# Multi-layer network with conditioned norms, recurrent and attention mixers, and feed-forward blocks

A Trainium2 kernel in Tile, and a series of changes to it. Each change is traced through the code, then its result is given.

Projections go through `gemm` or `gemm_t`; `gemm` loads weights in chunks of at most two 128-row blocks, splits each into a high and a low F32R part on ScalarE and VectorE, and adds three TensorE products per block in a PSUM bank. `norm_row` scales a 128-row tile into `xn` and stores a closure, `turn`, in `self.pending`; `turn` transposes `xn` and writes the columns of `hh` and `hl` that the next projection reads. `gemm` calls `run_pending` between chunks, so the transposes of one row tile fall among the matmuls of another. Modulation vectors for later layers come from `ada_one` generators, which `tick` advances between weight chunks. Tile derives the waits from the accesses in traced order and gives out slots per tag, while `issue_after` adds queue order only.

## The inputs

The reference program's inputs, by name, type and shape:

~~~text
x: float32 [1, 256, 1024]
c: float32 [1, 1024]
ctx: float32 [1, 256, 1024]
c_ctx: float32 [1024]
w_ada: float32 [2, 1024, 6144]
b_ada: float32 [2, 6144]
w_in: float32 [2, 1024, 2304]
w_four: float32 [2, 256, 256]
q_norm: float32 [2, 64]
k_norm: float32 [2, 64]
hg_lb_logits: float32 [2, 2, 256]
hg_norm: float32 [2, 64]
w_out: float32 [2, 1024, 1024]
w_gate: float32 [2, 1024, 2816]
w_up: float32 [2, 1024, 2816]
w_down: float32 [2, 2816, 1024]
final_norm: float32 [1024]
c_2: float32 [1, 1024]
ada_w_2: float32 [2, 1024, 6144]
ada_b_2: float32 [2, 6144]
norm_mix_2: float32 [2, 1024]
norm_ffn_2: float32 [2, 1024]
ffn_w_in_2: float32 [2, 1024, 5632]
ffn_w_out_2: float32 [2, 2816, 1024]
a_w_in_2: float32 [1, 1024, 1536]
a_w_out_2: float32 [1, 1024, 1024]
a_sink_2: float32 [1, 16]
b_w_in_2: float32 [1, 1024, 2304]
b_w_out_2: float32 [1, 512, 1024]
final_norm_2: float32 [1024]
~~~

## The kernel

This version passes the check below. Parts that the changes do not touch are left out, as marked.

~~~python
import math
from contextlib import ExitStack
import numpy as np
import concourse.bacc as bacc
import concourse.bass as bass
import concourse.tile as tile
from concourse import mybir
from concourse.bass_utils import run_bass_kernel_spmd
from concourse.masks import make_identity
F32 = mybir.dt.float32
F32R = mybir.dt.float32r
U32 = mybir.dt.uint32
AF = mybir.ActivationFunctionType
ALU = mybir.AluOpType
AX = mybir.AxisListType
PSUM = bass.MemoryType.PSUM
P = 128
D = 1024
KT = D // P
SEQ = 256
D_FF = 2816
PROJ_W = 2304
EPS = 1e-6
FAR = 2.0**60
LEVELS = (1, 2, 4, 8, 16, 32)
A_SLOPES = [2.0 ** (-8.0 * i / 16) for i in range(1, 17)]
B_SLOPES = [2.0 ** (-8.0 * i / 24) for i in range(1, 25)]
def f32(v):
    return float(np.float32(v))
def shape_constants():
# ... lines 31 to 51 left out
    s_, t_ = t[:, None], m[None]
    for i, b in enumerate(LEVELS):
        mask[:, i] = (s_ // (2 * b) == t_ // (2 * b)) & (s_ // b != t_ // b)
    mask[:, 6] = s_ == t_
    dist = np.abs(n[:, None] - n[None])
    d_a = np.where(dist <= 128, dist, FAR)
    pos = np.arange(SEQ)
    tok = pos // 64 + 4 * ((pos // 16) % 4) + 16 * (pos % 16)
    dist = np.abs(tok[:, None] - tok[None])
    d_b1 = np.where(dist <= 64, dist, FAR)
    d4 = np.where(tok[:P, None] % 4 == tok[None, :P] % 4, dist[:P, :P], FAR)
    d16 = np.where(tok[:P, None] % 16 == tok[None, :P] % 16, dist[:P, :P], FAR)
    d_b23 = np.concatenate([d4, d16], 1)
    f = lambda a: np.ascontiguousarray(a, np.float32)
    return {
        "k_rope": f(np.stack([cos, sin], 1)),
        "k_dft": f(dft),
        "k_bd": f(bd),
        "k_mask": np.ascontiguousarray(mask),
        "k_dist": f(np.concatenate([d_a, d_b1], 1)),
        "k_dist2": f(d_b23),
    }
class Net:
    def __init__(self, ctx, tc, A, out, taps=None, stop=None):
        self.tc, self.nc, self.A, self.out = tc, tc.nc, A, out
        self.taps, self.stop = taps or {}, stop
        self.uid = 0
        self.tail = 2
        self.pbufs = 2
        self.act_share, self.ev_share, self.lag = 2, 2, 3
        self.nfirst = 3
        self.more, self.odd = None, 0
        self.pending, self.pend_at = None, 2
        self.long_tail, self.head = 3, 3
        self.guards = []
        self.side_jobs()
        self.flip = 0
        pool = lambda name, bufs, **kw: ctx.enter_context(tc.tile_pool(name=name, bufs=bufs, **kw))
        self.cp = pool("const", 1)
        self.wp = pool("weights", 2)
        self.sp = pool("small", 2)
        self.gps = [pool("gates_a", 1), None]
        self.ps = pool("psum", 2, space=PSUM)
    def t(self, pool, shape, dt, tag, bufs=None):
        self.uid += 1
        kw = {} if bufs is None else {"bufs": bufs}
        return pool.tile(list(shape), dt, tag=tag, name=f"{tag}_{self.uid}", **kw)
    def mm_bank(self):
        return self.t(self.ps, [P, 512], F32, "mm", bufs=4)
    def tr_bank(self):
        return self.t(self.ps, [P, 512], F32, "tr", bufs=2)
    def ac_bank(self):
        return self.t(self.ps, [P, 512], F32, "ac", bufs=1)
    def qk_bank(self):
        return self.t(self.ps, [P, 512], F32, "qk", bufs=1)
    def copy(self, out, in_):
        self.flip ^= 1
        if self.flip:
            self.nc.scalar.copy(out, in_)
        else:
            self.nc.vector.tensor_copy(out, in_)
    def split(self, hi, lo, src):
        self.nc.scalar.copy(hi, src)
        return self.nc.vector.tensor_sub(lo, src, hi.bitcast(F32)).ins
    def mm3(self, out, lh, ll, rh, rl, start, stop):
        mm = self.nc.tensor.matmul
        mm(out, lh, rh, start=start, stop=False)
        mm(out, lh, rl, start=False, stop=False)
        mm(out, ll, rh, start=False, stop=stop)
    def tap(self, name, ap):
        if name in self.taps:
            self.nc.sync.dma_start(out=self.taps[name], in_=ap)
    def setup(self):
# ... lines 125 to 128 left out
        nc.vector.memset(self.ones, 1.0)
        self.mhalf = self.t(cp, [P, 16], F32, "mhalf")
        nc.vector.memset(self.mhalf, -0.5)
        self.cs = self.t(cp, [P, 24], F32, "cs")
        self.bcol = self.t(cp, [P, 6, KT], F32, "bcol")
        with self.tc.tile_pool(name="rows", bufs=1) as rp:
            rows = self.t(rp, [64, P], F32, "rows")
            cols = lambda a: a.rearrange("(k p) -> k p", p=P)
            for i, s in ((0, A["c"][0]), (1, A["c_ctx"]), (2, A["b_ada"][0])):
                n = s.shape[0] // P
# ... lines 139 to 154 left out
    def setup_late(self):
        nc, A = self.nc, self.A
        self.gcol = self.t(self.cp, [P, 32], F32, "gcol")
        with self.tc.tile_pool(name="rows2", bufs=1) as rp:
            rows = self.t(rp, [40, P], F32, "rows2")
            nc.sync.dma_start(out=rows[:8], in_=A["c_2"][0].rearrange("(k p) -> k p", p=P))
            for i, n in enumerate(("norm_mix_2", "norm_ffn_2")):
                nc.sync.dma_start(
                    out=rows[8 + 16 * i : 24 + 16 * i],
# ... lines 164 to 169 left out
    def load(self, pool, name, shape, src, dt=F32):
        tl = self.t(pool, shape, dt, name, bufs=1)
        self.nc.sync.dma_start(out=tl, in_=src)
        return tl
    def col_out(self, kind, ps, dest):
        if kind == "sc":
            self.nc.vector.tensor_scalar_add(dest, ps, 1.0)
        else:
            self.nc.vector.tensor_copy(dest, ps)
# ... lines 179 to 233 left out
    def ada_one(self, pool, w, b, j, pairs):
        nc = self.nc
        kind = ("sh", "sc", "g")[j % 3]
        dests = [self.mod_dest(m, j, pool if c == 1 else None) for m, c in pairs]
        accs = [self.t(pool, [P, D], F32, "acc", bufs=2) for _ in pairs]
        brow = self.t(pool, [1, D], F32, "brow", bufs=1)
        nc.sync.dma_start(out=brow, in_=b[j * D : j * D + D].unsqueeze(0))
        for k in range(KT):
            raw = self.t(pool, [P, D], F32, "adaw", bufs=3)
            nc.sync.dma_start(out=raw, in_=w[k * P : k * P + P, j * D : j * D + D])
            for acc, (_, c) in zip(accs, pairs):
                s = self.cs[:, c * 8 + k : c * 8 + k + 1]
                with self.tc.issue_after(self.anchor):
                    if k == 0:
                        nc.vector.tensor_scalar_mul(acc, raw, s)
                    else:
                        nc.vector.scalar_tensor_tensor(
                            acc, raw, s, acc, op0=ALU.mult, op1=ALU.add
                        )
                if k > 0:
                    yield
        for acc, dest in zip(accs, dests):
            nc.vector.tensor_add(acc[0:1], acc[0:1], brow)
            if kind == "g":
                for h in range(2):
                    ps = self.ac_bank()
                    s = slice(h * 512, h * 512 + 512)
                    nc.tensor.matmul(ps, self.ones, acc[:, s], start=True, stop=True)
                    nc.scalar.copy(dest[:, s], ps)
            else:
                junk = self.t(pool, [P, P], F32, "colj", bufs=1)
                cols = self.t(pool, [P, KT], F32, "cols", bufs=2)
                for h in range(2):
                    ps = self.ac_bank()
                    for i in range(4):
                        k = 4 * h + i
                        nc.tensor.transpose(
                            ps[:, i * P : i * P + P], acc[:, k * P : k * P + P], self.ident
                        )
                    for i in range(4):
                        k = 4 * h + i
                        nc.scalar.activation(
                            junk, ps[:, i * P : i * P + P], AF.Copy, accum_out=cols[:, k : k + 1]
                        )
                self.col_out(kind, cols, dest)
    def side_jobs(self, jobs=(), rate=0.0):
        self.jobs, self.rate, self.due = list(jobs), rate, 0.0
    def tick(self, all_=False):
        self.due += self.rate
        while self.jobs and (all_ or self.due >= 1.0):
            self.due -= 1.0
            if next(self.jobs[0], "end") == "end":
                self.jobs.pop(0)
    def mod_tiles(self, name, gates=True):
        cols = self.t(self.cp, [P, 4, KT], F32, f"cols_{name}")
        return cols, [None, None], gates
    def gate(self, mods, i, pool=None):
        mods[1][i] = self.t(pool or self.gps[i], [P, D], F32, "gate", bufs=1 if pool else 2)
    def mod_dest(self, mods, j, pool=None):
        cols, g, _ = mods
        if j % 3 == 2:
            self.gate(mods, j // 3, pool)
            return g[j // 3]
        return cols[:, 2 * (j // 3) + j % 3]
    def fold_gain(self, mods, i, gi):
        self.nc.vector.tensor_mul(
            mods[0][:, 2 * i + 1], mods[0][:, 2 * i + 1], self.gcol[:, gi * 8 : gi * 8 + 8]
        )
    def rstd(self, ss, n, width, tag):
        nc = self.nc
        r = self.t(self.sp, [P, n], F32, tag)
        nc.vector.tensor_scalar(r, ss, 1.0 / width, EPS, op0=ALU.mult, op1=ALU.add)
        nc.gpsimd.tensor_tensor(r, r, self.mhalf[:, :n], op=ALU.pow)
        return r
    def row_rstd(self, x, junk):
        nc = self.nc
        ss = self.t(self.sp, [P, 2], F32, "ss")
        for h in range(2):
            hs = slice(h * 512, h * 512 + 512)
            nc.scalar.activation(
                junk[:, hs], x[:, hs], AF.Square, scale=1 / 32, accum_out=ss[:, h : h + 1]
            )
        r = self.t(self.sp, [P, 1], F32, "rstd")
        nc.vector.tensor_scalar(r, ss[:, 0:1], ss[:, 1:2], EPS, op0=ALU.add, op1=ALU.add)
        nc.gpsimd.tensor_tensor(r, r, self.mhalf[:, :1], op=ALU.pow)
        return r
    def norm_t(self, pool, res, pair, sh, sc, hT, col0, permute=False):
        nc = self.nc
        hh, hl = hT
        xns = []
        for tt in pair:
            xn = self.t(pool, [P, D], F32, "xn", bufs=2)
            r = self.row_rstd(res[:, tt], xn)
            for h in range(2):
                hs = slice(h * 512, h * 512 + 512)
                nc.vector.tensor_scalar_mul(xn[:, hs], res[:, tt, hs], r)
            xns.append(xn)
        cs = slice(col0, col0 + 256)
        for k in range(0, KT, 2):
            ps = self.tr_bank().rearrange("p (k t) -> p k t", k=2)
            for i in range(2):
                for tt in range(2):
                    nc.tensor.transpose(
                        ps[:, i, tt * P : tt * P + P],
                        xns[tt][:, (k + i) * P : (k + i) * P + P],
                        self.ident,
                    )
            y = self.t(pool, [P, 2, 256], F32, "ynorm", bufs=2)
            for i in range(2):
                src, dst = ps[:, i], y[:, i]
                if permute:
                    src = src.rearrange("p (c b a) -> p c b a", a=4, b=4)
                    dst = dst.rearrange("p (a b c) -> p c b a", a=4, b=4)
                a, b = sc[:, k + i : k + i + 1], sh[:, k + i : k + i + 1]
                if i == 0:
                    nc.vector.tensor_scalar(dst, src, a, b, op0=ALU.mult, op1=ALU.add)
                else:
                    nc.scalar.activation(dst, src, AF.Identity, scale=a, bias=b)
            self.split(hh[:, k : k + 2, cs], hl[:, k : k + 2, cs], y)
    def norm_row(self, res, tt, sh, sc, hT, permute=False, gain=None):
        nc, pool = self.nc, self.more
        hh, hl = hT
        x = res[:, tt]
        xn = self.t(pool, [P, D], F32, "xn", bufs=2)
        halves = [slice(0, 512), slice(512, D)]
        ss = self.t(self.sp, [P, 4], F32, "ss")
        for h, hs in enumerate(halves):
            for i in range(1 if gain is None else 2):
                if i == 1:
                    nc.vector.tensor_mul(x[:, hs], x[:, hs], gain[:, hs])
                nc.scalar.activation(
                    xn[:, hs], x[:, hs], AF.Square, scale=1 / 32,
                    accum_out=ss[:, 2 * i + h : 2 * i + h + 1],
                )
        r = self.t(self.sp, [P, 2], F32, "rstd")
        add = dict(op0=ALU.add, op1=ALU.add)
        nc.vector.tensor_scalar(r[:, :1], ss[:, 0:1], ss[:, 1:2], EPS, **add)
        if gain is not None:
            nc.vector.tensor_scalar(
                r[:, 1:], r[:, :1], EPS, ss[:, 2:3], op0=ALU.mult, op1=ALU.add
            )
            nc.vector.tensor_add(r[:, 1:], r[:, 1:], ss[:, 3:4])
        nr = 1 if gain is None else 2
        nc.gpsimd.tensor_tensor(r[:, :nr], r[:, :nr], self.mhalf[:, :nr], op=ALU.pow)
        rn = r[:, nr - 1 : nr]
        a = nc.vector.tensor_scalar_mul(xn[:, halves[0]], x[:, halves[0]], rn)
        b = nc.scalar.mul(xn[:, halves[1]], x[:, halves[1]], rn)
        if tt == 1:
            n = self.head if not permute else 2
            self.guards = [None] * n + [(a.ins, b.ins)] * 4
        if gain is not None:
            nc.scalar.mul(x, x, r[:, :1])
        def turn():
            for k in range(0, KT, 4):
                ps = self.tr_bank().rearrange("p (k t) -> p k t", k=4)
                for i in range(4):
                    nc.tensor.transpose(ps[:, i], xn[:, (k + i) * P : (k + i) * P + P], self.ident)
                for j in (0, 2):
                    y = self.t(pool, [P, 2, P], F32, "ynorm", bufs=2)
                    for i in range(2):
                        kk = k + j + i
                        src, dst = ps[:, j + i], y[:, i]
                        if permute:
                            src = src.rearrange("p (c b a) -> p c b a", a=4, b=4)
                            dst = dst.rearrange("p (a b c) -> p c b a", a=4, b=4)
                        a, b = sc[:, kk : kk + 1], sh[:, kk : kk + 1]
                        if i == 0:
                            nc.vector.tensor_scalar(dst, src, a, b, op0=ALU.mult, op1=ALU.add)
                        else:
                            nc.scalar.activation(dst, src, AF.Identity, scale=a, bias=b)
                    ks = slice(k + j, k + j + 2)
                    if permute:
                        v = lambda m: m[:, ks].rearrange("p k (ab c) -> p k ab c", c=16)[
                            :, :, :, 8 * tt : 8 * tt + 8
                        ]
                        self.split(v(hh), v(hl), y.rearrange("p k (ab c) -> p k ab c", c=8))
                    else:
                        ts = slice(tt * P, tt * P + P)
                        self.split(hh[:, ks, ts], hl[:, ks, ts], y)
        self.run_pending()
        self.pending = turn
        if permute and tt == 1:
            self.run_pending()
    def norm_first(self, pool, srcs, sh, sc, hT):
        nc = self.nc
        xT = self.t(pool, [P, KT, 4, P], F32, "xT")
        for tt in range(4):
            x = self.t(pool, [P, D], F32, "x0", bufs=2)
            nc.sync.dma_start(out=x, in_=srcs[tt // 2][(tt % 2) * P : (tt % 2) * P + P])
            xn = self.t(pool, [P, D], F32, "xn", bufs=2)
            r = self.row_rstd(x, xn)
            nc.vector.tensor_scalar_mul(xn, x, r)
            for k0 in range(0, KT, 4):
                ps = self.tr_bank()
                for k in range(4):
                    nc.tensor.transpose(
                        ps[:, k * P : k * P + P],
                        xn[:, (k0 + k) * P : (k0 + k) * P + P],
                        self.ident,
                    )
                self.copy(xT[:, k0 : k0 + 4, tt], ps.rearrange("p (k t) -> p k t", k=4))
        yield
        hh, hl = hT
        for k in range(KT):
            y = self.t(pool, [P, 4, P], F32, "ynorm", bufs=3)
            for s in range(2):
                a, b = sc[s][:, k : k + 1], sh[s][:, k : k + 1]
                nc.vector.tensor_scalar(
                    y[:, 2 * s : 2 * s + 2], xT[:, k, 2 * s : 2 * s + 2], a, b,
                    op0=ALU.mult, op1=ALU.add,
                )
            self.split(hh[:, k], hl[:, k], y.rearrange("p t q -> p (t q)"))
    def weights(self, w, k0, kn, n0, nw):
        nc = self.nc
        raw = self.t(self.wp, [P, kn, nw], F32, "raw", bufs=3)
        if callable(w):
            for k in range(kn):
                w(raw[:, k], (k0 + k) * P)
        else:
            nc.sync.dma_start(
                out=raw,
                in_=w[k0 * P : (k0 + kn) * P, n0 : n0 + nw].rearrange("(k p) n -> p k n", p=P),
            )
        pool = self.wp
        if self.more is not None:
            self.odd ^= 1
            if self.odd:
                pool = self.more
        hi = self.t(pool, [P, kn, nw], F32R, "whi", bufs=3)
        lo = self.t(pool, [P, kn, nw], F32R, "wlo", bufs=3)
        guard = self.guards.pop(0) if self.guards else None
        with ExitStack() as es:
            for ins in guard or ():
                es.enter_context(self.tc.issue_after(ins))
            self.anchor = self.split(hi, lo, raw)
        return hi, lo
    def more_weights(self, name=None):
        if self.more is not None:
            self.more_pool.__exit__(None, None, None)
            self.more = None
        if name is not None:
            self.more_pool = self.tc.tile_pool(name=name, bufs=3, side="right")
            self.more, self.odd = self.more_pool.__enter__(), 0
    def run_pending(self):
        if self.pending is not None:
            f, self.pending = self.pending, None
            f()
    def gemm(self, xT, ktiles, w, w0, n0, nw, toks, bank=None, widths=None, after=None):
        xh, xl = xT
        acc = [(bank or self.mm_bank)() for _ in toks]
        kn = len(ktiles)
        chunks = [(c0, min(2, kn - c0)) for c0 in range(0, kn, 2)]
        ws = {}
        def chunk(ti, c):
            c0, cn = chunks[c]
            if c not in ws:
                ws[c] = self.weights(w, w0 + c0, cn, n0, nw)
            hi, lo = ws[c]
            ts = slice(toks[ti], toks[ti] + P)
            n = nw if widths is None else widths[ti]
            for k in range(cn):
                kk = ktiles[c0 + k]
                self.mm3(
                    acc[ti][:, :n],
                    xh[:, kk, ts],
                    xl[:, kk, ts],
                    hi[:, k, :n],
                    lo[:, k, :n],
                    start=c0 + k == 0,
                    stop=c0 + k == kn - 1,
                )
        n, nt = len(chunks), len(toks)
        long = self.more is not None and nt == 2
        tail = min(n, self.long_tail if long else self.tail)
        head = 0
        if self.pending is not None:
            if long and n > 2:
                head = min(self.head, n - tail)
            else:
                self.run_pending()
        for ti in range(nt if head else 0):
            for c in range(head):
                chunk(ti, c)
                if ti == 0:
                    self.tick()
                if c + 1 == self.pend_at:
                    self.run_pending()
            self.run_pending()
        for c in range(head, n - tail):
            for ti in range(nt):
                chunk(ti, c)
            self.tick()
        for ti in range(nt):
            for c in range(n - tail, n):
                if c == n - 1 and ti == nt - 1:
                    self.run_pending()
                chunk(ti, c)
            if after is not None:
                after(ti, acc[ti])
        for _ in range(tail):
            self.tick()
        return acc
    def gemm_t(self, xT, w, n0, nb, first=False):
# ... lines 537 to 544 left out
        for c, ts in steps:
            if c not in ws:
                ws[c] = self.weights(w, 2 * c, 2, n0, nb * P)
                self.tick()
            hi, lo = ws[c]
            for f in range(nb):
                fs = slice(f * P, f * P + P)
                for k in range(2):
                    kk = 2 * c + k
                    self.mm3(
                        acc[f][:, ts], hi[:, k, fs], lo[:, k, fs], xh[:, kk, ts], xl[:, kk, ts],
                        start=kk == 0 and ts.start == 0, stop=kk == KT - 1,
                    )
        return acc
    def residual(self, x, gate, ps, n0, nw):
        nc = self.nc
        tmp = self.t(self.sp, [P, 512], F32, "rtmp")
        nc.vector.tensor_mul(tmp[:, :nw], ps[:, :nw], gate[:, n0 : n0 + nw])
        nc.vector.tensor_add(x[:, n0 : n0 + nw], x[:, n0 : n0 + nw], tmp[:, :nw])
    def out_proj(self, xT, nk, w, w0, toks, targets, gates, after=None):
        for n0 in (0, 512):
            def done(i, a, n0=n0):
                self.residual(targets[i], gates[i], a, n0, 512)
                if n0 and after is not None:
                    after(i)
            self.gemm(xT, range(nk), w, w0, n0, 512, toks, after=done)
# ... lines 571 to 633 left out
        def turn():
            ps_in, hs, ptile, done = todo.pop(0)
            ps = self.tr_bank()
            with self.tc.issue_after(self.last_scores):
                for i in range(4):
                    self.nc.tensor.transpose(
                        ps[:, i * P : i * P + P], ps_in[:, i * P : i * P + P], self.ident
                    )
            src = ps.rearrange("p (h k q) -> p h k q", h=per, k=nkt)
            if (hs.start // per) % self.ev_share == 0:
                self.nc.vector.tensor_copy(ptile[:, hs], src)
            else:
                self.nc.scalar.copy(ptile[:, hs], src)
            if done is not None:
                done()
# ... lines 649 to 652 left out
            def done(ptile=ptile, vs=vs, out=out, alt=alt):
                out(self.pv(ptile, vs, alt))
# ... lines 655 to 699 left out
    def pv(self, pt, vs, alt=False):
        bank = self.qk_bank() if alt else self.ac_bank()
        o = bank[:, :256].rearrange("p (k q) -> p k q", k=2)
        for i, v in enumerate(vs):
            for e in range(2):
                self.nc.tensor.matmul(
                    o[e * 64 : e * 64 + 64], v, pt[:, e::2, i], start=i == 0, stop=i == len(vs) - 1
                )
        return o
    def heads_out(self, o, mT, kt0, col0, permuted=None):
        mh, ml = mT
        if permuted is None:
            cs = slice(col0, col0 + P)
            self.split(mh[:, kt0 : kt0 + 2, cs], ml[:, kt0 : kt0 + 2, cs], o)
        else:
            for k in range(2):
                view = lambda m: m[:, kt0 + k].rearrange("p (c b a) -> p a b c", a=4, b=4)[
                    :, 2 * permuted : 2 * permuted + 2
                ]
                src = o[:, k].rearrange("p (a b c) -> p a b c", a=2, b=4)
                self.split(view(mh), view(ml), src)
# ... lines 721 to 759 left out
    def q_store(self, pool, qn, dst, nh):
        nc = self.nc
        for h0 in range(0, nh, 4):
            n = min(4, nh - h0)
            ps = self.t(self.ps, [P, 512], F32, "qk", bufs=1)
            for h in range(n):
                nc.tensor.transpose(
                    ps[:, h * P : h * P + P], qn[:, h0 + h].bitcast(F32), self.ident
                )
            self.copy(
                dst[:, h0 : h0 + n], ps[:, : n * P].rearrange("p (h t) -> p h t", h=n)
            )
    def k_store(self, pool, k, nk, dst):
        nc = self.nc
        kv = k.rearrange("p (h d) -> p h d", d=64)
        step = min(nk, 4 if nk == 4 else 3)
        for h0 in range(0, nk, step):
            kn = self.t(pool, [P, 2, step, P], F32R, "knat", bufs=1)
            src = kv[:, h0 : h0 + step].unsqueeze(2).to_broadcast([P, step, 2, 64])
            dv = lambda i: kn[:, i].rearrange("p h (e d) -> p h e d", e=2)
            self.split(dv(0), dv(1), src)
            for i in range(2):
                self.q_store(pool, kn[:, i], dst[:, i, h0 : h0 + step], step)
# ... lines 783 to 835 left out
    def hgrn_levels(self, pool, f, xy, q):
# ... lines 837 to 864 left out
        for i, b in enumerate(LEVELS):
            half = lambda a: a.rearrange("p s (n h b) -> p s n h b", h=2, b=b)
            if q is not None:
# ... lines 868 to 870 left out
                nc.scalar.copy(kv[:, :, 1], half(xy)[:, 3, :, 1])
                def rhs(hs, c, b=b):
                    base = xy[hs, 1, c * 64 : c * 64 + 64]
                    return bass.AP(
                        base.tensor,
                        base.offset,
                        [list(base.ap[0]), [2 * b, 32 // b], [256 + b, 2], [1, b]],
                    )
# ... lines 879 to 999 left out
    def mix1(self, hp, pool, l, hT, late=None):
# ... lines 1001 to 1006 left out
        with self.tc.tile_pool(name=f"rope{l}", bufs=1) as rt:
# ... lines 1008 to 1014 left out
        if late is not None:
            self.side_jobs(late(es.enter_context(self.tc.tile_pool(name="late", bufs=1))), 1.0)
# ... lines 1017 to 1037 left out
        with self.tc.tile_pool(name=f"hg{l}", bufs=2) as hg:
# ... lines 1039 to 1089 left out
        with self.tc.tile_pool(name=f"att{l}", bufs=2) as ap:
# ... lines 1091 to 1100 left out
                        def scores(h, dst, seq=seq, nk=nk, kv=kv, qt=qt):
                            q = qsT[seq][:, h, qt * P : qt * P + P]
                            for i in range(2):
                                nc.tensor.matmul(
                                    dst, q, ksT[:, i, kv, :nk], start=i == 0, stop=i == 1
                                )
                        def out(o, seq=seq, kv=kv, qt=qt):
                            self.heads_out(o, mT, 2 + 2 * kv, seq * 256 + qt * P)
# ... lines 1109 to 1114 left out
        return mT
    def halves(self, hp):
        return (
            self.t(hp, [P, KT, 512], F32R, "hh", bufs=1),
            self.t(hp, [P, KT, 512], F32R, "hl", bufs=1),
        )
    def q_split(self, pool, u, qsT, tok0):
        nc = self.nc
        uv = u.rearrange("p (h d) -> p h d", d=64)
        nh = uv.shape[1]
        qn = self.t(pool, [P, 8, P], F32R, "qnat", bufs=self.qbufs)[:, :nh]
        nc.scalar.mul(qn[:, :, :64], uv, -0.125)
        nc.vector.scalar_tensor_tensor(
            qn[:, :, 64:], uv, -0.125, qn[:, :, :64].bitcast(F32),
            op0=ALU.mult, op1=ALU.subtract,
        )
        self.q_store(pool, qn, qsT[:, :, tok0 : tok0 + P], nh)
    def diag(self, pool, slopes):
        nc = self.nc
        n = len(slopes)
        dh = self.t(pool, [P, n, P], F32R, "diagh", bufs=3)
        dl = self.t(pool, [P, n, P], F32R, "diagl", bufs=3)
        for i, s in enumerate(slopes):
            nc.scalar.mul(dh[:, i], self.ident, f32(s))
            nc.vector.scalar_tensor_tensor(
                dl[:, i], self.ident, f32(s), dh[:, i].bitcast(F32),
                op0=ALU.mult, op1=ALU.subtract,
            )
        return dh, dl
    def mix_a(self, pool, hT, mT):
# ... lines 1145 to 1164 left out
        with self.tc.tile_pool(name="atta", bufs=2) as ap:
            self.mix_a_heads(pool, ap, hT, mT, dist, ksT, qsT, v, nsk)
    def mix_a_heads(self, pool, ap, hT, mT, dist, ksT, qsT, v, nsk):
        nc, w, toks = self.nc, self.A["a_w_in_2"][0], [0, 128]
        dgs = {}
        def before(kv):
            if kv % 2 == 0:
                acc = self.gemm(hT, range(KT), w, 0, kv * 256, 512, toks)
                for i, a in enumerate(acc):
                    self.q_split(pool, a, qsT[:, 4 * kv : 4 * kv + 8], i * P)
            dgs[kv] = self.diag(ap, A_SLOPES[4 * kv : 4 * kv + 4])
        groups = []
        for kv in range(4):
            for qt in range(2):
                def scores(h, dst, kv=kv, qt=qt):
                    mm = nc.tensor.matmul
                    dh, dl = dgs[kv]
                    mm(dst, dh[:, h % 4], dist[:, qt], start=True, stop=False)
                    mm(dst, dl[:, h % 4], dist[:, qt], start=False, stop=False)
                    q = qsT[:, h, qt * P : qt * P + P]
                    for i in range(2):
                        mm(dst, q, ksT[:, i, kv], start=False, stop=i == 1)
                groups.append((
                    range(4 * kv, 4 * kv + 4),
                    scores,
                    [v[:, k, kv * 64 : kv * 64 + 64] for k in range(2)],
                    lambda o, kv=kv, qt=qt: self.heads_out(o, mT, 2 * kv, qt * P),
                    (lambda kv=kv: before(kv)) if qt == 0 else None,
                    qt == 1,
                ))
        self.attention(ap, groups, 2, 256, sink=nsk)
    def mix_b(self, pool, hT, mT):
        nc, A = self.nc, self.A
        w = A["b_w_in_2"][0]
        toks = [0, 128]
        raw = self.t(pool, [P, 2, 256], F32, "knat", bufs=1)
        nc.sync.dma_start(
            out=raw, in_=A["k_dist"].rearrange("(q p) (s n) -> s p q n", p=P, s=2)[1]
        )
        raw2 = self.t(pool, [P, 256], F32, "knat", bufs=1)
        nc.sync.dma_start(out=raw2, in_=A["k_dist2"])
        dist = self.t(pool, [P, 3, 256], F32R, "dist", bufs=1)
        nc.vector.tensor_copy(dist[:, :2], raw)
        nc.vector.tensor_copy(dist[:, 2], raw2)
        v = self.t(pool, [P, 2, 384], F32, "v", bufs=1)
        ksT = self.t(pool, [P, 2, 6, 256], F32R, "ksT", bufs=1)
        qsT = self.t(pool, [P, 24, 256], F32R, "qsT", bufs=1)
        acc = self.gemm(hT, range(KT), w, 0, 1536, 384, toks)
        for i, a in enumerate(acc):
            self.k_store(pool, a[:, :384], 6, ksT[:, :, :, i * P : i * P + P])
        acc = self.gemm(hT, range(KT), w, 0, 1920, 384, toks)
        for i, a in enumerate(acc):
            self.copy(v[:, i], a[:, :384])
        self.more_weights()
        with self.tc.tile_pool(name="attb", bufs=2) as ap:
            self.mix_b_heads(pool, ap, hT, mT, dist, ksT, qsT, v)
    def mix_b_heads(self, pool, ap, hT, mT, dist, ksT, qsT, v):
# ... lines 1222 to 1224 left out
        def before(kv):
            for gs in ((0, 2), (2, 3)):
                n = (gs[1] - gs[0]) * 256
                load = lambda dst, k: nc.sync.dma_start(
                    out=dst.rearrange("p (g c) -> p g c", c=256),
                    in_=wq[kv, k : k + P, gs[0] : gs[1]],
                )
                acc = self.gemm(hT, range(KT), load, 0, 0, n, toks)
                for i, a in enumerate(acc):
                    h0 = 12 * kv + 4 * gs[0]
                    self.q_split(pool, a[:, :n], qsT[:, h0 : h0 + n // 64], i * P)
# ... lines 1236 to 1239 left out
        for kv in range(2):
            for qt in range(2):
                qs = slice(qt * P, qt * P + P)
                def scores(h, dst, kv=kv, qt=qt, qs=qs):
# ... lines 1244 to 1248 left out
                    ]
                    for g, (o, db, ks) in enumerate(segs):
                        dh, dl = dgs[kv][g]
                        mm(o, dh[:, h % 4], db, start=True, stop=False)
# ... lines 1253 to 1255 left out
                            mm(o, q, ksT[:, i, 2 * g + kv, ks], start=False, stop=i == 1)
                vs = [(k, kv) for k in range(2)] + [(qt, 2 + kv), (qt, 4 + kv)]
                groups.append((
                    range(4 * kv, 4 * kv + 4),
                    scores,
                    [v[:, k, g * 64 : g * 64 + 64] for k, g in vs],
                    lambda o, kv=kv, qt=qt: self.heads_out(o, mT, 2 * kv, qt * P, permuted=qt),
                    (lambda kv=kv: before(kv)) if qt == 0 else None,
                    qt == 1,
                ))
        self.attention(ap, groups, 4, 512)
    def sides(self, hT):
        return tuple(h[:, :, :256] for h in hT), tuple(h[:, :, 256:] for h in hT)
    def mixer_end(self, name, mT, nk, wout, res, m, hT, wf, jobs, rate, hp, nxt):
        tc, A = self.tc, self.A
        xr = [res[:, 0], res[:, 1]]
        toks = [0, 128]
        self.more_weights(f"more{name}")
        with tc.tile_pool(name=f"ffn{name}", bufs=1) as pool:
            gain = None
            if name == "1":
                gain = self.t(pool, [P, D], F32, "fing")
                self.nc.sync.dma_start(out=gain, in_=A["final_norm"].partition_broadcast(P))
            else:
                self.fold_gain(m, 1, 2 + int(name[1]))
            def to_ffn(tt):
                self.tap(f"mix{name}_{tt}", xr[tt])
                self.norm_row(res, tt, m[0][:, 2], m[0][:, 3], hT)
            self.out_proj(mT, nk, wout, 0, toks, xr, [m[1][0]] * 2, to_ffn)
            self.side_jobs([self.ada_one(pool, *a) for a in jobs], rate)
            self.due = -4 * rate
            def to_next(tt):
                if nxt is not None:
                    m2, li = nxt
                    if tt == 0:
                        self.fold_gain(m2, 0, li)
                        self.buf = self.halves(hp)
                    self.norm_row(
                        res, tt, m2[0][:, 0], m2[0][:, 1], self.sides(self.buf)[0],
                        permute=li == 1, gain=gain,
                    )
                self.tap(f"ffn{name}_{tt}", xr[tt])
            self.ffn(pool, hT, *wf, toks, xr, [m] * 2, (11, 11), to_next)
    def final_norm(self, x, w, tts, dst=None):
        nc, tc = self.nc, self.tc
        with tc.tile_pool(name="fin", bufs=2) as pool:
            g = self.t(pool, [P, D], F32, "fing", bufs=1)
            nc.sync.dma_start(out=g, in_=w.partition_broadcast(P))
            for i, tt in enumerate(tts):
                junk = self.t(pool, [P, D], F32, "finj")
                r = self.row_rstd(x[:, tt], junk)
                o = x[:, tt] if dst is None else junk
                nc.vector.scalar_tensor_tensor(o, x[:, tt], r, g, op0=ALU.mult, op1=ALU.mult)
                if dst is not None:
                    nc.sync.dma_start(out=dst[i * P : i * P + P], in_=o)
    def run(self):
        nc, tc, A = self.nc, self.tc, self.A
        tpool = lambda name, bufs=2: tc.tile_pool(name=name, bufs=bufs)
        self.setup()
        es = ExitStack()
        hp = es.enter_context(tpool("hT", 1))
        m0x, m0c = self.mod_tiles("0x"), self.mod_tiles("0c")
        m1x, m1c = self.mod_tiles("1x"), self.mod_tiles("1c")
        b0, b1 = self.mod_tiles("b0"), self.mod_tiles("b1")
        both = lambda p, j, bufs: self.ada_both(
            p, j, [self.mod_dest(m0x, j), self.mod_dest(m0c, j)], bufs
        )
        def reload(rc, rx):
            for n, r in (("ctx", rc), ("x", rx)):
                nc.sync.dma_start(out=r, in_=A[n][0].rearrange("(t p) d -> p t d", p=P))
        hT = self.halves(hp)
        with tpool("norm0", 1) as np_:
            first = self.norm_first(
                np_, (A["ctx"][0], A["x"][0]),
# ... lines 1330 to 1335 left out
            next(first, None)
        with tpool("mix0", 2) as pool:
            self.mask = self.load(pool, "mask", [P, 7, 64], A["k_mask"], U32)
            mT = self.mix1(hp, pool, 0, hT, late=lambda ap: [both(ap, j, 4) for j in (2, 3, 4)])
        self.gps[1] = es.enter_context(tpool("gates_f", 1))
        rp = es.enter_context(tpool("res", 1))
        res = self.t(rp, [P, 2, D], F32, "resx")
        cpool = ExitStack()
        resc = self.t(cpool.enter_context(tpool("resc", 1)), [P, 2, D], F32, "resc")
        reload(resc, res)
        allt, xt = [0, 128, 256, 384], [256, 384]
        rows = [resc[:, 0], resc[:, 1], res[:, 0], res[:, 1]]
        with tpool("ffn0", 1) as pool, tpool("norm", 1) as np_:
            for i, (r, m) in enumerate(((resc, m0c), (res, m0x))):
                s = slice(2 * i, 2 * i + 2)
                self.out_proj(mT, KT, A["w_out"][0], 0, allt[s], rows[s], [m[1][0]] * 2)
# ... lines 1352 to 1355 left out
            self.lower_bounds(np_)
            one = lambda *a: self.ada_one(pool, *a)
            jobs = [one(A["w_ada"][0], A["b_ada"][0], 5, [(m0x, 0), (m0c, 1)])]
            for j in range(6):
                pairs = [(m1x, 0), (m1c, 1)] if j < 2 else [(m1x, 0)]
                jobs.append(one(A["w_ada"][1], A["b_ada"][1], j, pairs))
            jobs += [one(A["ada_w_2"][0], A["ada_b_2"][0], j, [(b0, 2)]) for j in range(4)]
            self.side_jobs(jobs, 1.6)
            def after(i):
                nonlocal hT
                if i == 0:
                    hT = self.halves(hp)
                r, m = ((resc, m1c), (res, m1x))[i]
                for t in range(2):
                    self.tap(f"ffn0_{2 * i + t}", r[:, t])
                self.norm_t(np_, r, (0, 1), m[0][:, 0], m[0][:, 1], hT, 256 * i)
            self.ffn(pool, mT, A["w_gate"][0], A["w_up"][0], A["w_down"][0], allt, rows,
                     [m0c] * 2 + [m0x] * 2, (8, 7, 7), after)
        cpool.close()
        with tpool("mix1", 2) as pool:
            self.mask = self.load(pool, "mask", [P, 7, 64], A["k_mask"], U32)
            mT = self.mix1(hp, pool, 1, hT)
# ... lines 1378 to 1383 left out
        )
        for li, m in enumerate((b0, b1)):
            if self.stop in ("mix1", "ffn1", "mixb0", "ffnb0"):
                break
            left, right = self.sides(self.buf)
            self.ptbufs, self.qbufs, self.pbufs = 2, 1, (5, 3)[li]
            with tpool(f"mixb{li}", 2) as pool:
                (self.mix_a, self.mix_b)[li](pool, left, right)
            wi = A["ffn_w_in_2"][li]
# ... lines 1393 to 1397 left out
        self.more_weights()
        if self.stop is not None:
            es.close()
            return
        self.final_norm(res, A["final_norm_2"], (0, 1), dst=self.out[0])
        es.close()
def kernel(**inputs):
# ... lines 1405 to 1407 left out
    A = {
        n: nc.dram_tensor(n, a.shape, mybir.dt.from_np(a.dtype), kind="ExternalInput").ap()
        for n, a in arrays.items()
    }
    out = nc.dram_tensor("out_0_dram", (1, SEQ, D), F32, kind="ExternalOutput").ap()
# ... lines 1413 to 1417 left out
~~~

## The check

Each version is built for the chip and then run in the instruction-level simulator with its race detector on. The run must end, and the outputs must be finite and agree with the reference within bounds. A version can fail by a data race (a PSUM bank conflict among them), a semaphore race, a deadlock, NaN or inf, wrong values, a read of memory that it has not written, or a refusal by the build. The simulator fills memory that was never written with NaN and refuses most reads of bytes that still belong to an earlier tile. Tile gives a tile its slot at its first write; tiles of one tag take their slots in the order in which the code first writes them, while other ready work may be reordered; a deadlock over slots is found when the kernel is built.

## Change 1, to the kernel above

~~~diff
--- before.py
+++ after.py
@@ -357,27 +357,39 @@
         xn = self.t(pool, [P, D], F32, "xn", bufs=2)
         halves = [slice(0, 512), slice(512, D)]
         ss = self.t(self.sp, [P, 4], F32, "ss")
-        for h, hs in enumerate(halves):
-            for i in range(1 if gain is None else 2):
-                if i == 1:
-                    nc.vector.tensor_mul(x[:, hs], x[:, hs], gain[:, hs])
-                nc.scalar.activation(
-                    xn[:, hs], x[:, hs], AF.Square, scale=1 / 32,
-                    accum_out=ss[:, 2 * i + h : 2 * i + h + 1],
-                )
+        sq = lambda o, i, n: nc.scalar.activation(
+            o, i, AF.Square, scale=1 / 32, accum_out=ss[:, n : n + 1]
+        )
         r = self.t(self.sp, [P, 2], F32, "rstd")
-        add = dict(op0=ALU.add, op1=ALU.add)
-        nc.vector.tensor_scalar(r[:, :1], ss[:, 0:1], ss[:, 1:2], EPS, **add)
+        one, two = r[:, :1], r[:, 1:]
+        power = lambda a: nc.gpsimd.tensor_tensor(a, a, self.mhalf[:, :1], op=ALU.pow)
+        y = x
+        if gain is None:
+            for h, hs in enumerate(halves):
+                sq(xn[:, hs], x[:, hs], h)
+            nc.vector.tensor_scalar(one, ss[:, 0:1], ss[:, 1:2], EPS, op0=ALU.add, op1=ALU.add)
+        else:
+            y = xn
+            junk = self.t(pool, [P, 512], F32, "junk", bufs=1)
+            for h, hs in enumerate(halves):
+                sq(junk, x[:, hs], h)
+                nc.vector.tensor_mul(xn[:, hs], x[:, hs], gain[:, hs])
+                sq(junk, xn[:, hs], 2 + h)
+                if h == 0:
+                    nc.vector.tensor_scalar_add(two, ss[:, 0:1], EPS)
+                    nc.vector.scalar_tensor_tensor(
+                        ss[:, 2:3], two, EPS, ss[:, 2:3], op0=ALU.mult, op1=ALU.add
+                    )
+            nc.vector.scalar_tensor_tensor(
+                one, ss[:, 1:2], EPS, ss[:, 3:4], op0=ALU.mult, op1=ALU.add
+            )
+            nc.vector.tensor_add(one, one, ss[:, 2:3])
+        power(one)
+        a = nc.vector.tensor_scalar_mul(xn[:, halves[0]], y[:, halves[0]], one)
+        b = nc.scalar.mul(xn[:, halves[1]], y[:, halves[1]], one)
         if gain is not None:
-            nc.vector.tensor_scalar(
-                r[:, 1:], r[:, :1], EPS, ss[:, 2:3], op0=ALU.mult, op1=ALU.add
-            )
-            nc.vector.tensor_add(r[:, 1:], r[:, 1:], ss[:, 3:4])
-        nr = 1 if gain is None else 2
-        nc.gpsimd.tensor_tensor(r[:, :nr], r[:, :nr], self.mhalf[:, :nr], op=ALU.pow)
-        rn = r[:, nr - 1 : nr]
-        a = nc.vector.tensor_scalar_mul(xn[:, halves[0]], x[:, halves[0]], rn)
-        b = nc.scalar.mul(xn[:, halves[1]], x[:, halves[1]], rn)
+            nc.vector.tensor_add(two, two, ss[:, 1:2])
+            power(two)
         if tt == 1:
             n = self.head if not permute else 2
             self.guards = [None] * n + [(a.ins, b.ins)] * 4
@@ -410,6 +422,8 @@
                     else:
                         ts = slice(tt * P, tt * P + P)
                         self.split(hh[:, ks, ts], hl[:, ks, ts], y)
+            if gain is not None:
+                nc.vector.scalar_tensor_tensor(x, x, two, gain, op0=ALU.mult, op1=ALU.mult)
         self.run_pending()
         self.pending = turn
         if permute and tt == 1:
~~~

This change rewrites the `gain` branch of `norm_row` so that `gain` goes into `xn`, both row scales are formed separately, and `turn` closes with an update of `x` by `two` and `gain`. Two things are to be checked: whether `x` is multiplied by its own row scale and by `gain` exactly once in all, and whether the `gain` tile is still held when the last pending `turn` reads it.

`ss[:, 0:1]` and `ss[:, 1:2]` add up to the mean square m of a row of `x`; columns 2 and 3 add up to that of `x * gain`, here g. Before `power`, `one` holds EPS·(m + EPS) + g and `two` holds m + EPS. So `one` becomes the combined scale for `xn`, and `two` the row scale of `x`. The closing line of `turn` forms `x * two * gain`, which is already the whole update of `x`.

The line `nc.scalar.mul(x, x, r[:, :1])` still stands under `if gain is not None:`, and `r[:, :1]` is now `one`. In each call it follows `power(one)` and precedes the run of that call's `turn`, and Tile keeps the two writes of `x` in that order. Each row therefore leaves as x·one·two·gain. `xn` is right, since `y = xn` feeds it, but the residual stream carries one row scale too many.

The `gain` tile is no trouble: Tile's release of a tile depends on all its accessors, and `turn` is one. The residual rows are wrong.

Verdict: it gives wrong values.

Result: the version gave wrong values.

~~~text
output 0 (1, 256, 1024): relative error 1.123e+00 (under 2e-2 is asked for); farthest at (0, 47, 699): -5.951865196228027 for 2.355592966079712
~~~

## Change 2, to the kernel above

~~~diff
--- before.py
+++ after.py
@@ -376,11 +376,8 @@
         nr = 1 if gain is None else 2
         nc.gpsimd.tensor_tensor(r[:, :nr], r[:, :nr], self.mhalf[:, :nr], op=ALU.pow)
         rn = r[:, nr - 1 : nr]
-        a = nc.vector.tensor_scalar_mul(xn[:, halves[0]], x[:, halves[0]], rn)
-        b = nc.scalar.mul(xn[:, halves[1]], x[:, halves[1]], rn)
-        if tt == 1:
-            n = self.head if not permute else 2
-            self.guards = [None] * n + [(a.ins, b.ins)] * 4
+        nc.vector.tensor_scalar_mul(xn[:, halves[0]], x[:, halves[0]], rn)
+        nc.scalar.mul(xn[:, halves[1]], x[:, halves[1]], rn)
         if gain is not None:
             nc.scalar.mul(x, x, r[:, :1])
         def turn():
@@ -461,11 +458,7 @@
                 pool = self.more
         hi = self.t(pool, [P, kn, nw], F32R, "whi", bufs=3)
         lo = self.t(pool, [P, kn, nw], F32R, "wlo", bufs=3)
-        guard = self.guards.pop(0) if self.guards else None
-        with ExitStack() as es:
-            for ins in guard or ():
-                es.enter_context(self.tc.issue_after(ins))
-            self.anchor = self.split(hi, lo, raw)
+        self.anchor = self.split(hi, lo, raw)
         return hi, lo
     def more_weights(self, name=None):
         if self.more is not None:
~~~

This change removes the filling of `self.guards` in `norm_row` and the `issue_after` edges that `weights` took from it, leaving a plain `split`. Two things are to be checked: whether the `whi` and `wlo` writes may be ordered freely against the two `xn` scalings without a race or a slot deadlock, and whether `self.anchor` still holds the instruction that `ada_one` queues behind.

The two scalings read `x` and `rn` and write the halves of `xn`. A `split` in `weights` reads `raw` and writes `hi` and `lo`. Tags `xn`, `whi` and `wlo` have separate slots, so the two groups share no bytes and need no wait for data. `issue_after` adds a NoSync edge, which sets queue order and carries no semaphore. Waits come from tracked accesses, and those are unchanged.

For slots, tiles of one tag are first written in code order, and each `whi` of a pool after its third waits for the release of an earlier one, whatever the schedule. The kernel above builds with these waits plus the removed edges. Taking edges out of a graph without a circle cannot close one.

`split` ends in `return self.nc.vector.tensor_sub(lo, src, hi.bitcast(F32)).ins`, and `self.anchor` still receives it at every `weights` call. `ada_one` queues its VectorE accumulations behind that VectorE instruction. `turn` assigns its own `a` and `b`, so it misses nothing from the dropped names.

Verdict: it passes the check.

Result: the version passed the check.

## Change 3, on top of change 2

~~~diff
--- before.py
+++ after.py
@@ -83,7 +83,6 @@
         self.more, self.odd = None, 0
         self.pending, self.pend_at = None, 2
         self.long_tail, self.head = 3, 3
-        self.guards = []
         self.side_jobs()
         self.flip = 0
         pool = lambda name, bufs, **kw: ctx.enter_context(tc.tile_pool(name=name, bufs=bufs, **kw))
@@ -1276,7 +1275,6 @@
                 self.norm_row(res, tt, m[0][:, 2], m[0][:, 3], hT)
             self.out_proj(mT, nk, wout, 0, toks, xr, [m[1][0]] * 2, to_ffn)
             self.side_jobs([self.ada_one(pool, *a) for a in jobs], rate)
-            self.due = -4 * rate
             def to_next(tt):
                 if nxt is not None:
                     m2, li = nxt
~~~

This change deletes the initialisation of `self.guards` and the line in `mixer_end` that set `self.due` to `-4 * rate`, so side jobs start from zero. Two things are to be checked: whether no code still reads `self.guards`, and whether the earlier `ada_one` steps find their `gate`, `acc` and `ac` slots released by work that does not wait on them.

The list `self.guards` had a writer in `norm_row` and a reader in the pop of `weights`. The version it starts from has neither, and its `weights` ends in `self.anchor = self.split(hi, lo, raw)`. The initialisation served nobody.

`side_jobs` sets `self.due` to 0.0 and each `tick` adds `rate`, so pulls now come up to four calls of `tick` earlier. `tick` still pulls only `self.jobs[0]`, so `gate` and `acc` tiles are first written in the same order, and each waits for the same earlier tile of its tag and for that tile's same readers. A generator makes one `acc` per pair, on two slots, and its own closing transposes or matmuls are their last readers. A `gate` takes its slot only at `nc.scalar.copy(dest[:, s], ps)`, in the last step.

In `ada_one` an `ac` tile is filled by TensorE and emptied by ScalarE within one step, so the next `ac` tile waits on those reads alone. `issue_after(self.anchor)` points back to a `split` already traced. The move gives no slot wait a new source, and results arrive earlier for their users.

Verdict: it passes the check.

Result: the version passed the check.

## Change 4, on top of change 3

~~~diff
--- before.py
+++ after.py
@@ -408,8 +408,6 @@
                         self.split(hh[:, ks, ts], hl[:, ks, ts], y)
         self.run_pending()
         self.pending = turn
-        if permute and tt == 1:
-            self.run_pending()
     def norm_first(self, pool, srcs, sh, sc, hT):
         nc = self.nc
         xT = self.t(pool, [P, KT, 4, P], F32, "xT")
@@ -1275,6 +1273,7 @@
                 self.norm_row(res, tt, m[0][:, 2], m[0][:, 3], hT)
             self.out_proj(mT, nk, wout, 0, toks, xr, [m[1][0]] * 2, to_ffn)
             self.side_jobs([self.ada_one(pool, *a) for a in jobs], rate)
+            self.due = -4 * rate
             def to_next(tt):
                 if nxt is not None:
                     m2, li = nxt
~~~

This change drops the immediate `run_pending` after the second permuted row tile in `norm_row` and restores the negative start of `self.due`. Two things are to be checked: whether every `hh` and `hl` column that the next `gemm` reads is written by `turn` before that read, and whether the delayed `ada_one` jobs finish before their `mods` are used.

With `permute`, `v` views the 256 columns as 16 groups of 16, and `turn` writes `8 * tt : 8 * tt + 8` of each. The first 128 columns are 8 groups: the `turn` of `tt == 0` writes 64 of them, that of `tt == 1` the other 64. By the end of `norm_row` for `tt == 1` the first `turn` has run and the second is left in `self.pending`.

`mix_b` reads this buffer in its first `gemm`. `self.more` is set and `toks` has two entries, so `long` holds; with 4 chunks, `tail` is 3 and `head` is `min(3, 1)`. The head loop issues `chunk(0, 0)`, finds `c + 1` unequal to `pend_at`, and only afterwards calls `self.run_pending()`. The first matmul of `mm3` reads `xh[:, kk, ts]` with 64 of 128 columns unwritten. `hh` has `bufs=1`, so those bytes belong to the earlier `hh` tile. Tile sees the write after the read and does not make the read wait for it. A chip would multiply stale values.

`self.due = -4 * rate` only moves pulls up to four ticks later, as in the kernel above.

Verdict: it reads memory that it has not written, or goes out of bounds.

Result: the version read memory that it had not written, or went out of bounds.

~~~text
RuntimeError: Attempt to read data for sbuf tensor hh_2509_12856 (id: 1875) accessed memory that's potentially conflicting with
  - hh_1960_10065 (line 97, 
~~~

## Change 5, on top of change 3

~~~diff
--- before.py
+++ after.py
@@ -83,6 +83,7 @@
         self.more, self.odd = None, 0
         self.pending, self.pend_at = None, 2
         self.long_tail, self.head = 3, 3
+        self.guards = []
         self.side_jobs()
         self.flip = 0
         pool = lambda name, bufs, **kw: ctx.enter_context(tc.tile_pool(name=name, bufs=bufs, **kw))
@@ -408,8 +409,6 @@
                         self.split(hh[:, ks, ts], hl[:, ks, ts], y)
         self.run_pending()
         self.pending = turn
-        if permute and tt == 1:
-            self.run_pending()
     def norm_first(self, pool, srcs, sh, sc, hT):
         nc = self.nc
         xT = self.t(pool, [P, KT, 4, P], F32, "xT")
@@ -457,7 +456,11 @@
                 pool = self.more
         hi = self.t(pool, [P, kn, nw], F32R, "whi", bufs=3)
         lo = self.t(pool, [P, kn, nw], F32R, "wlo", bufs=3)
-        self.anchor = self.split(hi, lo, raw)
+        guard = self.guards.pop(0) if self.guards else None
+        with ExitStack() as es:
+            for ins in guard or ():
+                es.enter_context(self.tc.issue_after(ins))
+            self.anchor = self.split(hi, lo, raw)
         return hi, lo
     def more_weights(self, name=None):
         if self.more is not None:
~~~

This change drops the immediate `run_pending` after the second permuted row tile in `norm_row`, and restores an empty `self.guards` with its pop in `weights`. Two things are to be checked: whether `weights` issues its `split` and sets `self.anchor` when `self.guards` is never filled, and whether the deferred `turn` writes all `hh` and `hl` columns before the first `gemm` chunk reads them.

The constructor sets `self.guards = []`, and `norm_row` in the version it starts from puts nothing in it. So `guard` is None, `guard or ()` gives an empty loop, the `ExitStack` holds no context, and `self.split(hi, lo, raw)` runs once and leaves its VectorE instruction in `self.anchor`. This place holds.

When `tt` is 1, the `turn` of row tile 0 has run by the end of `norm_row`, which now only stores its own. The permuted view `v` gives tile 1 positions 8 to 15 of every 16 columns, so of columns 0 to 127 it owns 64. In `mix_b`, the first `gemm` has 4 chunks and two tokens blocks with `self.more` set: `tail` is 3 and `head` is 1. `chunk(0, 0)` is traced first, and `self.run_pending()` follows the inner loop.

That chunk's opening matmul takes `xh[:, kk, ts]` over columns 0 to 127, before the stored `turn` has written its 64. The `hh` tag has one slot, so they still hold the earlier `hh` tile. No wait can order a write traced later before this read, and on a chip the products would be wrong too.

Verdict: it reads memory that it has not written, or goes out of bounds.

Result: the version read memory that it had not written, or went out of bounds.

~~~text
RuntimeError: Attempt to read data for sbuf tensor hh_2509_12856 (id: 1875) accessed memory that's potentially conflicting with
  - hh_1960_10065 (line 98, 
~~~

## Change 6, to the kernel above

~~~diff
--- before.py
+++ after.py
@@ -357,32 +357,42 @@
         xn = self.t(pool, [P, D], F32, "xn", bufs=2)
         halves = [slice(0, 512), slice(512, D)]
         ss = self.t(self.sp, [P, 4], F32, "ss")
-        for h, hs in enumerate(halves):
-            for i in range(1 if gain is None else 2):
-                if i == 1:
-                    nc.vector.tensor_mul(x[:, hs], x[:, hs], gain[:, hs])
-                nc.scalar.activation(
-                    xn[:, hs], x[:, hs], AF.Square, scale=1 / 32,
-                    accum_out=ss[:, 2 * i + h : 2 * i + h + 1],
-                )
+        sq = lambda o, i, n: nc.scalar.activation(
+            o, i, AF.Square, scale=1 / 32, accum_out=ss[:, n : n + 1]
+        )
         r = self.t(self.sp, [P, 2], F32, "rstd")
-        add = dict(op0=ALU.add, op1=ALU.add)
-        nc.vector.tensor_scalar(r[:, :1], ss[:, 0:1], ss[:, 1:2], EPS, **add)
+        one, two = r[:, :1], r[:, 1:]
+        power = lambda a: nc.gpsimd.tensor_tensor(a, a, self.mhalf[:, :1], op=ALU.pow)
+        y = x
+        if gain is None:
+            for h, hs in enumerate(halves):
+                sq(xn[:, hs], x[:, hs], h)
+            nc.vector.tensor_scalar(one, ss[:, 0:1], ss[:, 1:2], EPS, op0=ALU.add, op1=ALU.add)
+        else:
+            y = xn
+            junk = self.t(pool, [P, 512], F32, "junk", bufs=1)
+            for h, hs in enumerate(halves):
+                sq(junk, x[:, hs], h)
+                nc.vector.tensor_mul(xn[:, hs], x[:, hs], gain[:, hs])
+                sq(junk, xn[:, hs], 2 + h)
+                if h == 0:
+                    nc.vector.tensor_scalar_add(two, ss[:, 0:1], EPS)
+                    nc.vector.scalar_tensor_tensor(
+                        ss[:, 2:3], two, EPS, ss[:, 2:3], op0=ALU.mult, op1=ALU.add
+                    )
+            nc.vector.scalar_tensor_tensor(
+                one, ss[:, 1:2], EPS, ss[:, 3:4], op0=ALU.mult, op1=ALU.add
+            )
+            nc.vector.tensor_add(one, one, ss[:, 2:3])
+        power(one)
+        a = nc.vector.tensor_scalar_mul(xn[:, halves[0]], y[:, halves[0]], one)
+        b = nc.scalar.mul(xn[:, halves[1]], y[:, halves[1]], one)
         if gain is not None:
-            nc.vector.tensor_scalar(
-                r[:, 1:], r[:, :1], EPS, ss[:, 2:3], op0=ALU.mult, op1=ALU.add
-            )
-            nc.vector.tensor_add(r[:, 1:], r[:, 1:], ss[:, 3:4])
-        nr = 1 if gain is None else 2
-        nc.gpsimd.tensor_tensor(r[:, :nr], r[:, :nr], self.mhalf[:, :nr], op=ALU.pow)
-        rn = r[:, nr - 1 : nr]
-        a = nc.vector.tensor_scalar_mul(xn[:, halves[0]], x[:, halves[0]], rn)
-        b = nc.scalar.mul(xn[:, halves[1]], x[:, halves[1]], rn)
+            nc.vector.tensor_add(two, two, ss[:, 1:2])
+            power(two)
         if tt == 1:
             n = self.head if not permute else 2
             self.guards = [None] * n + [(a.ins, b.ins)] * 4
-        if gain is not None:
-            nc.scalar.mul(x, x, r[:, :1])
         def turn():
             for k in range(0, KT, 4):
                 ps = self.tr_bank().rearrange("p (k t) -> p k t", k=4)
@@ -410,6 +420,8 @@
                     else:
                         ts = slice(tt * P, tt * P + P)
                         self.split(hh[:, ks, ts], hl[:, ks, ts], y)
+            if gain is not None:
+                nc.vector.scalar_tensor_tensor(x, x, two, gain, op0=ALU.mult, op1=ALU.mult)
         self.run_pending()
         self.pending = turn
         if permute and tt == 1:
~~~

This change rewrites the `gain` branch of `norm_row` to build `xn` from `x` times `gain`, and moves the scaling of `x` by `two` and `gain` to the end of `turn`. Two things are to be checked: whether the pool that holds `gain` is still open when each pending `turn` runs, and whether `x` is updated before `residual` next reads it.

`gain` lies in the pool that `mixer_end` opens as `ffn{name}`, and the closing line of `turn` reads it. The `turn` of tile 0 has run by the end of `norm_row` for `tt == 1`, inside that block. The `turn` of tile 1 stays in `self.pending` for a later `run_pending`, and may be traced past the end of the `with`. Tile schedules only on leaving the TileContext, and a tile's release depends on all its accessors, this read included. So a later pool gets the bytes only after it. `turn` itself uses `xn` and `ynorm` from `self.more`, PSUM `tr` banks, `hh`, `hl`, `two`, and `x` from the `res` pool, so it waits on no tile of that later pool.

`x` is next changed by `residual`, which `out_proj` calls only through the `after` of a `gemm`. A `gemm` over `range(KT)`, as `mix_a_heads` calls before that, has 4 chunks, so if a closure is pending it runs it in the head loop or the `else` branch, before its tail loop. The update of `x` is therefore traced first, and Tile makes `residual` wait. Its factor is `two`, (m + EPS)^-0.5 for the row's mean square m, times `gain`, once each.

Verdict: it passes the check.

Result: the version passed the check.

## Change 7, to the kernel above

~~~diff
--- before.py
+++ after.py
@@ -461,11 +461,7 @@
                 pool = self.more
         hi = self.t(pool, [P, kn, nw], F32R, "whi", bufs=3)
         lo = self.t(pool, [P, kn, nw], F32R, "wlo", bufs=3)
-        guard = self.guards.pop(0) if self.guards else None
-        with ExitStack() as es:
-            for ins in guard or ():
-                es.enter_context(self.tc.issue_after(ins))
-            self.anchor = self.split(hi, lo, raw)
+        self.anchor = self.split(hi, lo, raw)
         return hi, lo
     def more_weights(self, name=None):
         if self.more is not None:
~~~

This change makes `weights` call `split` directly, without popping `self.guards` or entering `issue_after`, while `norm_row` still assigns that list. Two things are to be checked: whether the `whi` and `wlo` splits need no edge behind the `xn` scalings to keep slots free of deadlock and data free of races, and whether the unread `self.guards` entries affect nothing else.

`norm_row` still builds `[None] * n + [(a.ins, b.ins)] * 4`, with `n` 3 or 2, so the removed code held at most four splits behind the two `xn` scalings. That edge was a NoSync one: it placed instructions on a queue and signalled nothing. The scalings read `x` and `rn` and write `xn`; a split reads `raw` and writes `hi` and `lo`. With separate tags these are separate bytes, so either order gives the same data.

A split waits for its `raw` load and for a `whi` and a `wlo` slot, three per pool. Because tiles of a tag are first written in code order, the order in which they take slots is fixed by the code. The kernel above builds with all of these waits and the extra edges, so the smaller set of edges has no circle either.

The list is replaced whole when `tt == 1`, so it never exceeds seven entries, and an entry only names instructions already traced. Storing it emits nothing and takes no slot. `self.anchor` receives the `.ins` of each split's `tensor_sub`, so `ada_one` keeps its VectorE predecessor.

Verdict: it passes the check.

Result: the version passed the check.
